# A change to a kernel

A Trainium2 kernel in Tile. Each change is traced through the code before it is run; then its result is given, and at the end why.

## The inputs

From the reference program:

~~~python
D_MODEL = 1024
BATCH = 1
SEQ = 2048
DEPTH = 1
EXPAND = 2
D_MIX = EXPAND * D_MODEL
GROUP_W = D_MIX // 2
RET_HEADS = 8
RET_HEAD_DIM = GROUP_W // RET_HEADS
CHUNK = 128
ROPE_THETA = 10000.0
POOL_WINDOWS = (2, 4, 8, 16)
N_POOL = len(POOL_WINDOWS)
POOL_C = GROUP_W // N_POOL
N_PROJ = 6
EPS = 1e-6
kernel_name = "hybrid_retention_pool_parallel_heads"
_drawn_inputs = setup_inputs
def setup_inputs(seed: int = 0) -> dict:
    key = jax.random.key(seed)
    ks = jax.random.split(key, 10)
    x = jax.random.normal(ks[0], (BATCH, SEQ, D_MODEL), jnp.float32)
    offs = jax.random.randint(ks[1], (BATCH, 1), 0, 1024, dtype=jnp.int32)
    positions = (offs + jnp.arange(SEQ, dtype=jnp.int32)[None, :]).astype(jnp.int32)
    w_in = jax.random.normal(ks[2], (DEPTH, D_MODEL, N_PROJ * GROUP_W), jnp.float32) * D_MODEL ** -0.5
    w_out = jax.random.normal(ks[3], (DEPTH, D_MIX, D_MODEL), jnp.float32) * D_MIX ** -0.5
    pool_w = jax.random.normal(ks[4], (DEPTH, N_POOL, POOL_C, POOL_C), jnp.float32) * POOL_C ** -0.5
    pool_scale = 1.0 + 0.1 * jax.random.normal(ks[5], (DEPTH, GROUP_W), jnp.float32)
    ret_norm_g = 1.0 + 0.02 * jax.random.normal(ks[6], (DEPTH, GROUP_W), jnp.float32)
    pre_norm_g = 1.0 + 0.02 * jax.random.normal(ks[7], (DEPTH, D_MODEL), jnp.float32)
    post_norm_g = 1.0 + 0.02 * jax.random.normal(ks[8], (DEPTH, D_MODEL), jnp.float32)
    return {"x": x, "positions": positions, "w_in": w_in, "w_out": w_out,
            "pool_w": pool_w, "pool_scale": pool_scale, "ret_norm_g": ret_norm_g,
            "pre_norm_g": pre_norm_g, "post_norm_g": post_norm_g}
def setup_inputs(seed=0):
    import zlib
    import numpy as np
    out = dict(_drawn_inputs(seed))
    spreads = {}
    factors = {}
    for name, (base, spread) in spreads.items():
        noise = np.random.default_rng([zlib.crc32(name.encode()), seed]).standard_normal(out[name].shape)
        drawn = base * np.exp(spread * noise) if base else spread * noise
        out[name] = __import__('jax').numpy.asarray(drawn.astype(out[name].dtype))
    for name, factor in factors.items():
        out[name] = (out[name] * factor).astype(out[name].dtype)
    return out
~~~

## The kernel

This version passes the check below.

~~~python
import math
from contextlib import ExitStack
import numpy as np
import concourse.bass as bass
import concourse.tile as tile
from concourse import mybir
from concourse._compat import with_exitstack
F32 = mybir.dt.float32
F32R = mybir.dt.float32r
I32 = mybir.dt.int32
AF = mybir.ActivationFunctionType
ALU = mybir.AluOpType
P = 128
SEQ = 2048
DM = 1024
KT = DM // P
KH = KT // 2
BLK = 512
NBLK = SEQ // BLK
CPB = BLK // P
HEADS = 8
HD = 128
FT = 16
EPS = 1e-6
NX, NXH, NT = 13, 6, 16
WINDOWS = (2, 4, 8, 16)
HIST = 16
MAGIC = 12582912.0
RSQRT_SEED = 1597463007.0
PI_SAFE = 3.1415925
GAMMAS = [1.0 - 2.0 ** (-5.0 - h) for h in range(HEADS)]
C_ID, C_TRI, C_G2, C_EPS, C_CNT, C_INVF, C_SGN, C_HPI = 0, 128, 256, 264, 272, 336, 337, 338
C_W = 339
def _two_pi_parts():
    rest = 2.0 * math.pi
    parts = []
    for _ in range(3):
        m, e = math.frexp(rest)
        part = math.ldexp(math.floor(m * 256.0), e - 8)
        parts.append(part)
        rest -= part
    parts.append(float(np.float32(rest)))
    return parts
def _constants():
    c = np.zeros((P, C_W), np.float64)
    idx = np.arange(P, dtype=np.float64)
    c[:, C_ID:C_ID + P] = np.eye(P)
    c[:, C_TRI:C_TRI + P] = idx[:, None] <= idx[None, :]
    for h, g in enumerate(GAMMAS):
        c[:, C_G2 + h] = g ** (P - 1.0 - idx) * HD ** -0.5
        c[:, C_EPS + h] = EPS * g ** (-2.0 * (idx + 1.0))
    for i, w in enumerate(WINDOWS):
        c[:, C_CNT + i * HIST:C_CNT + (i + 1) * HIST] = 1.0 / np.minimum(np.arange(HIST) + 1.0, w)
    half = HD // 2
    expo = -(np.arange(half, dtype=np.float32) / np.float32(half))
    c[:, C_INVF] = np.tile(10000.0 ** expo.astype(np.float64), 2)
    c[:, C_SGN] = np.where(idx < half, -1.0, 1.0)
    c[:, C_HPI] = math.pi / 2.0
    return c.astype(np.float32)
PRODUCTS = {1: ("a", True), 6: ("b", True), 2: ("a", False), 5: ("c", True), 7: ("b", False),
            4: ("b", False), 3: ("c", False)}
@with_exitstack
def layer_kernel(ctx: ExitStack, tc: tile.TileContext, x, xt, pos, wt, wut, wo, pw, cols, postg, const, out):
    nc = tc.nc
    kp = ctx.enter_context(tc.tile_pool(name="kp", bufs=1))
    res = ctx.enter_context(tc.tile_pool(name="res", bufs=1))
    wp = ctx.enter_context(tc.tile_pool(name="wp", bufs=1))
    tmp = ctx.enter_context(tc.tile_pool(name="tmp", bufs=1))
    sml = ctx.enter_context(tc.tile_pool(name="sml", bufs=3))
    ps = ctx.enter_context(tc.tile_pool(name="ps", bufs=1, space=bass.MemoryType.PSUM))
    dr = ctx.enter_context(tc.tile_pool(name="dr", bufs=1, space=bass.MemoryType.DRAM))
    warm = kp.tile([P, 1], F32, name="warm")
    nc.vector.memset(warm, 0.0)
    nc.scalar.activation(out=warm, in_=warm, func=AF.Silu)
    cst = kp.tile([P, C_W], F32, name="cst")
    col = kp.tile([P, 3 * KT], F32, name="col")
    ones = kp.tile([P, P], F32, name="ones")
    ident = cst[:, C_ID:C_ID + P]
    tri4 = cst[:, C_TRI:C_TRI + P].unsqueeze(1).broadcast_to([P, CPB, P])
    wf = [dr.tile([P, DM], F32, name=f"wf{f}", tag=f"wf{f}") for f in range(KT)]
    yd = [dr.tile([P, FT, BLK], F32, name=f"yd{b}", tag=f"yd{b}") for b in range(NBLK)]
    part = [dr.tile([P, DM], F32, name=f"part{s}", tag=f"part{s}") for s in range(SEQ // P)]
    state = [kp.tile([P, HD], F32, name=f"state{h}", tag=f"state{h}") for h in range(HEADS)]
    hist = [kp.tile([P, HIST], F32, name=f"hist{f}", tag=f"hist{f}") for f in range(KT)]
    def X(name):
        return wp.tile([P, BLK], F32, name=name, tag="x", bufs=NX)
    def XH(name):
        return wp.tile([P, BLK], F32, name=name, tag="xh", bufs=NXH)
    def T(name):
        return tmp.tile([P, BLK + HIST], F32, name=name, tag="t", bufs=NT)
    def acc(name):
        return ps.tile([P, BLK], F32, name=name, tag="acc", bufs=4)
    def rps(name):
        return ps.tile([P, BLK], F32, name=name, tag="rt", bufs=4)
    def r32(ap):
        return ap.bitcast(F32R)
    def rsqrt(v, n, name):
        y = sml.tile([P, n], F32, name=f"y_{name}", tag=f"rsy{n}")
        t = sml.tile([P, n], F32, name=f"t_{name}", tag=f"rst{n}")
        nc.vector.tensor_scalar(out=y.bitcast(I32), in0=v.bitcast(I32), scalar1=-0.5, scalar2=RSQRT_SEED,
                                op0=ALU.mult, op1=ALU.add)
        for _ in range(3):
            nc.vector.scalar_tensor_tensor(out=t, in0=y, scalar=-0.5, in1=v, op0=ALU.mult, op1=ALU.mult)
            nc.vector.tensor_tensor(out=t, in0=t, in1=y, op=ALU.mult)
            nc.vector.scalar_tensor_tensor(out=y, in0=t, scalar=1.5, in1=y, op0=ALU.add, op1=ALU.mult)
        return y
    def split(hi, lo, val, eng=None):
        nc.scalar.copy(out=r32(hi), in_=val)
        (eng or nc.vector).tensor_tensor(out=r32(lo), in0=val, in1=hi, op=ALU.subtract)
    slots = []
    def slot():
        if slots:
            for stage in slots.pop(0):
                stage()
    def later(i, stage):
        while len(slots) <= i:
            slots.append([])
        slots[i].append(stage)
    class Resident:
        def __init__(self, n):
            self.n, self.raw, self.hi, self.lo = n, {}, {}, {}
        def tile(self, name):
            return res.tile([P, DM], F32, name=f"{name}_{self.n}", tag="rl", bufs=15)
        def pair(self, name):
            return [self.tile(f"{name}_{q}") for q in range(2)]
        def at(self, p, j):
            s = slice((j % 2) * BLK, (j % 2 + 1) * BLK)
            return r32(self.hi[p][j // 2][:, s]), r32(self.lo[p][j // 2][:, s])
        def combine(self, b11, b12, b21, b22):
            def op(eng, name, a, b, alu):
                t = self.pair(name)
                for q in range(2):
                    if b is b12 or a is b12:
                        for j in range(2):
                            s = slice(j * BLK, (j + 1) * BLK)
                            aa = a[2 * q + j] if a is b12 else a[q][:, s]
                            bb = b[2 * q + j] if b is b12 else b[q][:, s]
                            eng.tensor_tensor(out=t[q][:, s], in0=aa, in1=bb, op=alu)
                    else:
                        eng.tensor_tensor(out=t[q], in0=a[q], in1=b[q], op=alu)
                return t
            t1 = op(nc.gpsimd, "t1", b11, b12, ALU.subtract)
            t2 = op(nc.vector, "t2", b22, t1, ALU.add)
            self.split(1, b11)
            t4 = op(nc.vector, "t4", b21, t2, ALU.subtract)
            self.split(6, t2)
            t3 = op(nc.gpsimd, "t3", b12, b22, ALU.subtract)
            self.split(2, b21)
            self.split(5, t1)
            self.split(7, t3)
            self.split(4, t4, nc.gpsimd)
            self.split(3, b22)
        def split(self, p, val, eng=None):
            self.hi[p], self.lo[p] = [], []
            for q in range(2):
                hi = res.tile([P, DM], F32, name=f"rh{p}{q}_{self.n}", tag="rh", bufs=14)
                lo = self.tile(f"rl{p}{q}")
                split(hi, lo, val[q], eng)
                self.hi[p].append(hi)
                self.lo[p].append(lo)
    def load_h(r, b0, b1):
        b11 = r.pair("b11")
        b12 = [X(f"b12_{r.n}_{j}") for j in range(KH)]
        for q in range(2):
            nc.sync.dma_start(out=b11[q], in_=xt[b0, q])
            for j in range(2):
                nc.sync.dma_start(out=b12[2 * q + j], in_=xt[b1, q][:, j * BLK:(j + 1) * BLK])
        b22, b21 = r.pair("b22"), r.pair("b21")
        for q in range(2):
            nc.sync.dma_start(out=b22[q], in_=xt[b1, 2 + q])
        for q in range(2):
            nc.sync.dma_start(out=b21[q], in_=xt[b0, 2 + q])
        return b11, b12, b21, b22
    def resident_h(r, loaded, b0, b1):
        b11, b12, b21, b22 = loaded
        def scale(ap, k, b):
            nc.vector.scalar_tensor_tensor(out=ap, in0=ap, scalar=col[:, k:k + 1], in1=rb[b],
                                           op0=ALU.mult, op1=ALU.mult)
        half = [slice(j * BLK, (j + 1) * BLK) for j in range(2)]
        for j in range(KH):
            scale(b11[j // 2][:, half[j % 2]], j, b0)
            scale(b12[j], j, b1)
        for t, b in ((b22, b1), (b21, b0)):
            for j in range(KH):
                scale(t[j // 2][:, half[j % 2]], KH + j, b)
        r.combine(b11, b12, b21, b22)
    def resident_o(n, f0):
        r = Resident(n)
        def load(name, f, c0):
            t = r.pair(name)
            for q in range(2):
                nc.sync.dma_start(out=t[q].rearrange("p (f c) -> p f c", f=2),
                                  in_=wo[f + 2 * q:f + 2 * q + 2, :, c0:c0 + BLK].rearrange("f p c -> p f c"))
            return t
        b11 = load("b11", f0, 0)
        b12 = [X(f"b12_{n}_{j}") for j in range(KH)]
        for j in range(KH):
            nc.sync.dma_start(out=b12[j], in_=wo[f0 + j, :, BLK:2 * BLK])
        b22 = load("b22", f0 + KH, BLK)
        b21 = load("b21", f0 + KH, 0)
        r.combine(b11, b12, b21, b22)
        return r
    class Unit:
        def __init__(self, name, quads, uses):
            self.name, self.quads, self.uses = name, quads, uses
            self.op, self.bank = {}, {}
        def load(self):
            self.raw = {}
            for q in ("21", "22", "11", "12"):
                t = X(f"a{q}_{self.name}")
                view = self.quads[q]
                dst = t if len(view.shape) == 2 else t.rearrange("p (f t) -> p f t", f=KH)
                nc.sync.dma_start(out=dst, in_=view)
                self.raw[q] = t
        def add(self, k, a, b, eng):
            t = X(f"s{k}_{self.name}")
            eng.tensor_tensor(out=t, in0=a, in1=b, op=ALU.add)
            self.raw[k] = t
        def split(self, p, k, eng=None):
            hi, lo = XH(f"h{p}_{self.name}"), X(f"l{p}_{self.name}")
            split(hi, lo, self.raw.pop(k), eng)
            self.op[p] = (hi, lo)
        def prep(self, i):
            raw = self.raw
            if i == 0:
                self.add("S1", raw["21"], raw["22"], nc.gpsimd)
                self.add("S3", raw["11"], raw["21"], nc.gpsimd)
            elif i == 1:
                self.add("S2", raw["S1"], raw["11"], nc.vector)
                self.split(1, "11")
            elif i == 2:
                self.add("S4", raw["S2"], raw["12"], nc.gpsimd)
                self.split(6, "S2")
            elif i == 3:
                self.split(2, "12")
            elif i == 4:
                self.split(5, "S1")
            elif i == 5:
                self.split(7, "S3")
            elif i == 7:
                self.split(4, "22", nc.gpsimd)
            elif i == 8:
                self.split(3, "S4")
        def product(self, p, r):
            bank, opens = PRODUCTS[p]
            if opens:
                self.bank[bank] = acc(f"{bank}_{self.name}")
            o = self.bank[bank]
            whi, wlo = self.op.pop(p)
            for j in range(KH):
                ws = slice(j * P, (j + 1) * P)
                wh, wl = r32(whi[:, ws]), r32(wlo[:, ws])
                mh, ml = r.at(p, j)
                more = {"skip_group_check": not opens}
                nc.tensor.matmul(o, wh, mh, start=opens and j == 0, stop=False, **more)
                nc.tensor.matmul(o, wh, ml, start=False, stop=False, **more)
                nc.tensor.matmul(o, wl, mh, start=False, stop=j == KH - 1, **more)
            n = self.name
            if p == 1:
                self.x1 = T(f"x1_{n}")[:, :BLK]
                nc.scalar.copy(out=self.x1, in_=o)
            elif p == 6:
                nc.vector.tensor_tensor(out=o, in0=o, in1=self.x1, op=ALU.subtract)
                self.u2 = T(f"u2_{n}")[:, :BLK]
                nc.scalar.copy(out=self.u2, in_=o)
            elif p == 2:
                self.uses["11"](o, True)
            elif p == 5:
                self.x5 = T(f"x5_{n}")[:, :BLK]
                nc.scalar.copy(out=self.x5, in_=o)
            elif p == 7:
                def c22(dst):
                    nc.vector.tensor_tensor(out=dst, in0=o, in1=self.x5, op=ALU.subtract)
                self.uses["22"](c22, False)
            elif p == 4:
                self.uses["21"](o, True)
            elif p == 3:
                def c12(dst):
                    nc.vector.tensor_tensor(out=dst, in0=o, in1=self.u2, op=ALU.subtract)
                self.uses["12"](c12, False)
    def landed(c, in_psum, name):
        if in_psum:
            t = T(name)[:, :BLK]
            nc.scalar.copy(out=t, in_=c)
            return t
        t = T(name)[:, :BLK]
        c(t)
        return t
    def stats_rows(b, tiles):
        ss = sml.tile([P, 2 * CPB], F32, name=f"ss{b}", tag="ss", bufs=4)
        for st in range(CPB):
            for j in range(2):
                r = tiles(st, j)
                nc.sync.dma_start(out=r, in_=x[b * BLK + st * P:b * BLK + (st + 1) * P, j * BLK:(j + 1) * BLK])
                nc.scalar.activation(out=r, in_=r, func=AF.Square, accum_out=ss[:, 2 * st + j:2 * st + j + 1])
        return ss
    def first_stats(loaded):
        b11, b12, b21, b22 = loaded
        ss = rps("ss")
        n = 0
        for b, tiles in ((0, b11), (1, b12), (1, b22), (0, b21)):
            for j in range(KH):
                src = tiles[j] if tiles is b12 else tiles[j // 2][:, (j % 2) * BLK:(j % 2 + 1) * BLK]
                sq = T(f"sq{n}")[:, :BLK]
                nc.scalar.activation(out=sq, in_=src, func=AF.Square)
                for c in range(CPB):
                    nc.tensor.matmul(ss[:, CPB * b + c:CPB * b + c + 1], sq[:, c * P:(c + 1) * P], ones[:, 0:1],
                                     start=n == 0 and c == 0, stop=n == 4 * KH - 1 and c == CPB - 1,
                                     skip_group_check=True)
                n += 1
        return [ss[:, CPB * b:CPB * (b + 1)] for b in range(2)]
    def row_sums(b, ss):
        v = sml.tile([P, CPB], F32, name=f"rs{b}", tag="rs")
        s2 = ss.rearrange("p (s j) -> p s j", j=2)
        nc.vector.tensor_tensor(out=v, in0=s2[:, :, 0], in1=s2[:, :, 1], op=ALU.add)
        return v
    def scale_h(b, ss):
        v = sml.tile([P, CPB], F32, name=f"ms{b}", tag="ms")
        nc.vector.tensor_scalar(out=v, in0=ss, scalar1=1.0 / DM, scalar2=EPS, op0=ALU.mult, op1=ALU.add)
        rs = rsqrt(v, CPB, f"h{b}")
        dg = T(f"dg{b}")
        dg3 = dg[:, :BLK].rearrange("p (s t) -> p s t", s=CPB)
        nc.vector.tensor_tensor(out=dg3, in0=ident.unsqueeze(1).broadcast_to([P, CPB, P]),
                                in1=rs.unsqueeze(2).broadcast_to([P, CPB, P]), op=ALU.mult)
        return dg
    rb = {}
    def spread_h(b, dg):
        o = rps(f"rb{b}")
        nc.tensor.matmul(o, ones, dg[:, :BLK], start=True, stop=True)
        rb[b] = T(f"rb{b}")[:, :BLK]
        nc.vector.tensor_copy(out=rb[b], in_=o)
    tabs = {}
    def tables(b):
        pi = T(f"pos{b}")[:, :BLK].bitcast(I32)
        nc.sync.dma_start(out=pi, in_=pos[:, b * BLK:(b + 1) * BLK].broadcast_to([P, BLK]))
        ang, kk = T(f"ang{b}")[:, :BLK], T(f"kk{b}")[:, :BLK]
        nc.vector.tensor_scalar(out=ang, in0=pi, scalar1=cst[:, C_INVF:C_INVF + 1], scalar2=None, op0=ALU.mult)
        nc.vector.tensor_scalar(out=kk, in0=ang, scalar1=1.0 / (2.0 * math.pi), scalar2=MAGIC,
                                op0=ALU.mult, op1=ALU.add)
        nc.vector.tensor_scalar(out=kk, in0=kk, scalar1=MAGIC, scalar2=None, op0=ALU.subtract)
        for c in _two_pi_parts():
            nc.vector.scalar_tensor_tensor(out=ang, in0=kk, scalar=-c, in1=ang, op0=ALU.mult, op1=ALU.add)
        nc.vector.tensor_scalar(out=ang, in0=ang, scalar1=PI_SAFE, scalar2=-PI_SAFE, op0=ALU.min, op1=ALU.max)
        cs = tmp.tile([P, BLK], F32, name=f"cos{b}", tag="cos", bufs=2)
        sn = tmp.tile([P, BLK], F32, name=f"sin{b}", tag="sin", bufs=2)
        nc.scalar.activation(out=sn, in_=ang, func=AF.Sin, scale=cst[:, C_SGN:C_SGN + 1])
        nc.scalar.activation(out=kk, in_=ang, func=AF.Abs)
        nc.scalar.activation(out=cs, in_=kk, func=AF.Sin, scale=-1.0, bias=cst[:, C_HPI:C_HPI + 1])
        tabs[b] = cs, sn
    def rope(c, in_psum, b, name):
        o = T(f"rot_{name}")[:, :BLK]
        if in_psum:
            p = c
        else:
            c(o)
            p = o
        sw = T(f"sw_{name}")[:, :BLK]
        nc.scalar.copy(out=sw[0:64, :], in_=p[64:128, :])
        nc.scalar.copy(out=sw[64:128, :], in_=p[0:64, :])
        nc.vector.tensor_tensor(out=o, in0=p, in1=tabs[b][0], op=ALU.mult)
        nc.gpsimd.tensor_tensor(out=sw, in0=sw, in1=tabs[b][1], op=ALU.mult)
        nc.vector.tensor_tensor(out=o, in0=o, in1=sw, op=ALU.add)
        return o
    chunks = [slice(c * P, (c + 1) * P) for c in range(CPB)]
    class Head:
        def __init__(self, h, b):
            self.h, self.b, self.n = h, b, f"{h}_{b}"
            self.gam = GAMMAS[h] ** P
        def scores(self):
            n = self.n
            tp = rps(f"kt{n}")
            for c in chunks:
                nc.tensor.transpose(out=tp[:, c], in_=self.k[:, c], identity=ident)
            sp = rps(f"sp{n}")
            for c in chunks:
                nc.tensor.matmul(sp[:, c], self.k[:, c], self.q[:, c], start=True, stop=True)
            self.kn = T(f"kn{n}")[:, :BLK]
            nc.scalar.copy(out=self.kn, in_=tp)
            self.sT = T(f"sT{n}")[:, :BLK]
            nc.vector.scalar_tensor_tensor(out=self.sT.rearrange("p (c t) -> p c t", c=CPB),
                                           in0=sp.rearrange("p (c t) -> p c t", c=CPB),
                                           scalar=1.0 / self.gam, in1=tri4, op0=ALU.mult, op1=ALU.mult)
        def values(self):
            tp = rps(f"vt{self.n}")
            for c in chunks:
                nc.tensor.transpose(out=tp[:, c], in_=self.vT[:, c], identity=ident)
            self.v = T(f"vn{self.n}")[:, :BLK]
            nc.vector.tensor_scalar(out=self.v, in0=tp, scalar1=cst[:, C_G2 + self.h:C_G2 + self.h + 1],
                                    scalar2=None, op0=ALU.mult)
        def states(self):
            n, b, h = self.n, self.b, self.h
            kv = rps(f"kv{n}")
            self.r = [state[h]]
            n_kv = CPB - 1 if b == NBLK - 1 else CPB
            for i in range(n_kv):
                c = chunks[i]
                nc.tensor.matmul(kv[:, c], self.kn[:, c], self.v[:, c], start=True, stop=True)
            for i in range(CPB - 1):
                r = tmp.tile([P, HD], F32, name=f"r{n}_{i}", tag="r", bufs=6)
                if i == 0 and b == 0:
                    nc.vector.tensor_copy(out=r, in_=kv[:, chunks[i]])
                else:
                    nc.vector.scalar_tensor_tensor(out=r, in0=self.r[-1], scalar=self.gam, in1=kv[:, chunks[i]],
                                                   op0=ALU.mult, op1=ALU.add)
                self.r.append(r)
            self.last = kv[:, chunks[-1]] if n_kv == CPB else None
        def outputs(self):
            n, b, h = self.n, self.b, self.h
            op = rps(f"op{n}")
            for i, c in enumerate(chunks):
                first = b == 0 and i == 0
                nc.tensor.matmul(op[:, c], self.sT[:, c], self.v[:, c], start=True, stop=first)
                if not first:
                    nc.tensor.matmul(op[:, c], self.q[:, c], self.r[i], start=False, stop=True)
            if self.last is not None:
                nc.vector.scalar_tensor_tensor(out=state[h], in0=self.r[CPB - 1], scalar=self.gam, in1=self.last,
                                               op0=ALU.mult, op1=ALU.add)
            bst = sml.tile([P, CPB, 6], F32, name=f"bst{n}", tag="bst")
            mv = sml.tile([P, CPB, 2], F32, name=f"mv{n}", tag="mv")
            for i, c in enumerate(chunks):
                nc.vector.bn_stats(out=bst[:, i, :], in_=op[:, c])
                nc.vector.bn_aggr(out=mv[:, i, :], in_=bst[:, i, :])
            var = sml.tile([P, CPB], F32, name=f"var{n}", tag="var")
            nc.vector.tensor_scalar(out=var, in0=mv[:, :, 1], scalar1=cst[:, C_EPS + h:C_EPS + h + 1],
                                    scalar2=None, op0=ALU.add)
            rs = rsqrt(var, CPB, f"o{n}")
            self.on = T(f"on{n}")[:, :BLK]
            for i, c in enumerate(chunks):
                nc.vector.tensor_scalar(out=self.on[:, c], in0=op[:, c], scalar1=mv[:, i, 0:1],
                                        scalar2=rs[:, i:i + 1], op0=ALU.subtract, op1=ALU.mult)
        def gated(self):
            tp = rps(f"ot{self.n}")
            for c in chunks:
                nc.tensor.transpose(out=tp[:, c], in_=self.on[:, c], identity=ident)
            nc.vector.scalar_tensor_tensor(out=self.sg, in0=tp, scalar=col[:, KT + self.h:KT + self.h + 1],
                                           in1=self.sg, op0=ALU.mult, op1=ALU.mult)
            nc.gpsimd.dma_start(out=yd[self.b][:, self.h, :], in_=self.sg)
    def w_quads(f1, f2):
        lo, hi = slice(0, BLK), slice(BLK, 2 * BLK)
        return {"11": f1[:, lo], "12": f1[:, hi], "21": f2[:, lo], "22": f2[:, hi]}
    def head_units(h, b0, b1):
        p0, p1 = Head(h, b0), Head(h, b1)
        def q0(c, i):
            p0.q = rope(c, i, b0, f"q{p0.n}")
        def q1(c, i):
            p1.q = rope(c, i, b1, f"q{p1.n}")
        def k0(c, i):
            p0.k = rope(c, i, b0, f"k{p0.n}")
        def k1(c, i):
            p1.k = rope(c, i, b1, f"k{p1.n}")
        def q1_last(c, i):
            q1(c, i)
            later(1, p0.scores)
            later(3, p1.scores)
        def silu(p, c, i):
            p.sg = T(f"sg{p.n}")[:, :BLK]
            if not i:
                c(p.sg)
                c = p.sg
            nc.scalar.activation(out=p.sg, in_=c, func=AF.Silu)
        def v0(c, i):
            p0.vT = landed(c, i, f"vT{p0.n}")
            later(1, p0.values)
            later(2, p0.states)
            later(4, p0.outputs)
            later(7, p0.gated)
        def v1(c, i):
            p1.vT = landed(c, i, f"vT{p1.n}")
            later(1, p1.values)
            later(2, p1.states)
            later(4, p1.outputs)
            later(7, p1.gated)
        def g0(c, i):
            silu(p0, c, i)
        def g1(c, i):
            silu(p1, c, i)
        return [Unit(f"qk{h}_{b0}", w_quads(wt[h], wt[HEADS + h]), {"11": q0, "12": q1_last, "21": k0, "22": k1}),
                Unit(f"vg{h}_{b0}", w_quads(wt[2 * HEADS + h], wt[3 * HEADS + h]),
                     {"11": v0, "12": v1, "21": g0, "22": g1})]
    def pool_unit(f, b0, b1):
        g = f // 2
        win, E = WINDOWS[g], BLK + HIST
        sg, ub = {}, {}
        def gate(b):
            def use(c, i):
                t = T(f"gp{f}_{b}")[:, :BLK]
                if not i:
                    c(t)
                    c = t
                nc.scalar.activation(out=t, in_=c, func=AF.Silu)
                sg[b] = t
                mix(b)
            return use
        def values(b):
            def use(c, i):
                u = T(f"ub{f}_{b}")
                nc.vector.tensor_copy(out=u[:, :HIST], in_=hist[f])
                if i:
                    nc.scalar.copy(out=u[:, HIST:], in_=c)
                else:
                    c(u[:, HIST:])
                nc.vector.tensor_copy(out=hist[f], in_=u[:, BLK:])
                ub[b] = u
                mix(b)
            return use
        def mix(b):
            if b not in sg or b not in ub:
                return
            n, u = f"{f}_{b}", ub[b]
            src, step = u, 1
            while step < win:
                dst = T(f"w{n}_{step}")
                s0 = 2 * step - 1
                nc.gpsimd.tensor_tensor(out=dst[:, s0:], in0=src[:, s0:], in1=src[:, s0 - step:E - step], op=ALU.add)
                src, step = dst, 2 * step
            mx = T(f"mx{n}")[:, :BLK]
            nc.vector.scalar_tensor_tensor(out=mx, in0=src[:, HIST:], scalar=1.0 / win, in1=u[:, HIST:],
                                           op0=ALU.mult, op1=ALU.subtract)
            if b == 0:
                c0 = C_CNT + g * HIST
                nc.vector.tensor_tensor(out=mx[:, :HIST], in0=src[:, HIST:2 * HIST], in1=cst[:, c0:c0 + HIST],
                                        op=ALU.mult)
                nc.vector.tensor_tensor(out=mx[:, :HIST], in0=mx[:, :HIST], in1=u[:, HIST:2 * HIST],
                                        op=ALU.subtract)
            nc.vector.scalar_tensor_tensor(out=mx, in0=mx, scalar=col[:, 2 * KT + f:2 * KT + f + 1], in1=sg[b],
                                           op0=ALU.mult, op1=ALU.mult)
            nc.gpsimd.dma_start(out=yd[b][:, KT + f, :], in_=mx)
        return Unit(f"up{f}_{b0}", w_quads(wf[f], wt[4 * HEADS + f]),
                    {"11": values(b0), "12": values(b1), "21": gate(b0), "22": gate(b1)})
    pg = []
    def y_quads(s, f0):
        b, c0 = s // CPB, (s % CPB) * P
        return [yd[b][:, f0 + KH * k:f0 + KH * (k + 1), c0:c0 + P] for k in range(2)]
    def out_unit(s, f0, last):
        a1, a2 = y_quads(s, f0), y_quads(s + 1, f0)
        quads = {"11": a1[0], "12": a1[1], "21": a2[0], "22": a2[1]}
        rows = {"1": s, "2": s + 1}
        n = f"o{s}_{f0}"
        def place(t, q):
            j = int(q[1]) - 1
            return t[rows[q[0]]][:, j * BLK:(j + 1) * BLK]
        def store(q):
            def use(c, i):
                t = landed(c, i, f"pt{q}_{n}")
                nc.gpsimd.dma_start(out=place(part, q), in_=t)
            return use
        if not last:
            return Unit(n, quads, {q: store(q) for q in quads})
        o = {}
        s2 = sml.tile([P, 4], F32, name=f"s2_{n}", tag="s2")
        def total(q):
            def use(c, i):
                pt = T(f"pt{q}_{n}")[:, :BLK]
                nc.sync.dma_start(out=pt, in_=place(part, q))
                if i:
                    t = T(f"ot{q}_{n}")[:, :BLK]
                    nc.vector.tensor_tensor(out=t, in0=c, in1=pt, op=ALU.add)
                else:
                    t = landed(c, i, f"ot{q}_{n}")
                    nc.gpsimd.tensor_tensor(out=t, in0=t, in1=pt, op=ALU.add)
                o[q] = t
                k = 2 * (int(q[0]) - 1) + int(q[1]) - 1
                nc.scalar.activation(out=pt, in_=t, func=AF.Square, scale=1.0 / 32.0, accum_out=s2[:, k:k + 1])
                if len(o) == 4:
                    finish()
            return use
        def finish():
            v = sml.tile([P, 2], F32, name=f"ov{n}", tag="ov")
            s3 = s2.rearrange("p (s j) -> p s j", j=2)
            nc.vector.scalar_tensor_tensor(out=v, in0=s3[:, :, 0], scalar=EPS, in1=s3[:, :, 1],
                                           op0=ALU.add, op1=ALU.add)
            rs = rsqrt(v, 2, f"f{n}")
            for q in ("11", "22", "21", "12"):
                k, j = int(q[0]) - 1, int(q[1]) - 1
                t = o[q]
                row = rows[q[0]]
                xr = T(f"xr{q}_{n}")[:, :BLK]
                nc.sync.dma_start(out=xr, in_=x[row * P:(row + 1) * P, j * BLK:(j + 1) * BLK])
                nc.vector.scalar_tensor_tensor(out=t, in0=t, scalar=rs[:, k:k + 1], in1=pg[j],
                                               op0=ALU.mult, op1=ALU.mult)
                nc.gpsimd.tensor_tensor(out=t, in0=t, in1=xr, op=ALU.add)
                nc.sync.dma_start(out=out[row * P:(row + 1) * P, j * BLK:(j + 1) * BLK], in_=t)
        return Unit(n, quads, {q: total(q) for q in quads})
    def load_pool(g, tile):
        r, phi, plo = (tile(f"pw{k}{g}")[:, :BLK] for k in "rhl")
        nc.sync.dma_start(out=r, in_=pw[g])
        split(phi, plo, r, nc.gpsimd)
        return phi, plo
    def load_fold(g, dh, wide):
        n = f"{g}{dh}"
        if wide:
            r, hi, lo = (res.tile([P, DM], F32, name=f"wu{k}{n}", tag="rh", bufs=14) for k in "rhl")
            nc.sync.dma_start(out=r, in_=wut[2 * g + dh])
            split(hi, lo, r, nc.gpsimd)
            return [(hi[:, ct * BLK:(ct + 1) * BLK], lo[:, ct * BLK:(ct + 1) * BLK]) for ct in range(2)]
        out = []
        for ct in range(2):
            r, hi, lo = (T(f"wu{k}{n}{ct}")[:, :BLK] for k in "rhl")
            nc.sync.dma_start(out=r, in_=wut[2 * g + dh][:, ct * BLK:(ct + 1) * BLK])
            split(hi, lo, r, nc.gpsimd)
            out.append((hi, lo))
        return out
    def fold_pool_weights(g, dh, pool, w):
        phi, plo = pool
        fold = [T(f"wf{g}{j}{dh}")[:, :BLK] for j in range(2)]
        for kk in range(2):
            o = acc(f"wf{g}_{dh}{kk}")
            for e in range(2):
                for ct in range(2):
                    whi, wlo = w[ct]
                    d0 = (2 * kk + e) * P
                    ds = slice(d0, d0 + P)
                    cs = slice(ct * 256, (ct + 1) * 256)
                    oe = o[:, e * 256:(e + 1) * 256]
                    nc.tensor.matmul(oe, r32(whi[:, ds]), r32(phi[:, cs]), start=(ct == 0), stop=False)
                    nc.tensor.matmul(oe, r32(whi[:, ds]), r32(plo[:, cs]), start=False, stop=False)
                    nc.tensor.matmul(oe, r32(wlo[:, ds]), r32(phi[:, cs]), start=False, stop=(ct == 1))
            for j in range(2):
                nc.scalar.copy(out=fold[j][:, kk * 256:(kk + 1) * 256].rearrange("p (e c) -> p e c", e=2),
                               in_=o.rearrange("p (e c) -> p e c", e=2)[:, :, j * P:(j + 1) * P])
        for j in range(2):
            nc.gpsimd.dma_start(out=wf[2 * g + j][:, dh * BLK:(dh + 1) * BLK], in_=fold[j])
    def mixer_units(b0, b1, lead):
        units = []
        pool = [pool_unit(f, b0, b1) for f in range(KT)]
        for h in range(HEADS):
            units += head_units(h, b0, b1)
            if h >= lead:
                units.append(pool.pop(0))
        return units + pool
    nc.vector.memset(ones, 1.0)
    for f in range(KT):
        nc.vector.memset(hist[f], 0.0)
    def first():
        pools = {0: load_pool(0, X)}
        wide = {(0, dh): load_fold(0, dh, True) for dh in range(2)}
        nc.sync.dma_start(out=cst, in_=const)
        nc.sync.dma_start(out=col, in_=cols)
        r = Resident(0)
        raws = load_h(r, 0, 1)
        line[0][2].load()
        ss = first_stats(raws)
        for dh in range(2):
            fold_pool_weights(0, dh, pools[0], wide[0, dh])
        for b in range(2):
            spread_h(b, scale_h(b, ss[b]))
        pools[1] = load_pool(1, T)
        resident_h(r, raws, 0, 1)
        for k in range(6):
            line[0][2].prep(k)
        tables(0)
        tables(1)
        for g in range(1, 4):
            if g > 1:
                pools[g] = load_pool(g, T)
            for dh in range(2):
                fold_pool_weights(g, dh, pools[g], load_fold(g, dh, False))
        return r
    def second():
        r = Resident(1)
        resident_h(r, load_h(r, 2, 3), 2, 3)
        return r
    def third():
        for j, tag in enumerate(("cos", "sin")):
            t = tmp.tile([P, BLK], F32, name=f"pg{j}", tag=tag, bufs=2)
            nc.sync.dma_start(out=t, in_=postg[:, j * BLK:(j + 1) * BLK].broadcast_to([P, BLK]))
            pg.append(t)
        return resident_o(2, 0)
    def stats_next(b):
        ss = stats_rows(b, lambda st, j: T(f"xs{b}_{st}{j}")[:, :BLK])
        later(4, lambda: spread_h(b, scale_h(b, row_sums(b, ss))))
    NS = SEQ // P
    phases = [
        (first, mixer_units(0, 1, 2)),
        (second, mixer_units(2, 3, 2)),
        (third, [out_unit(s, 0, False) for s in range(0, NS, 2)]),
        (lambda: resident_o(3, KT), [out_unit(s, KT, True) for s in range(0, NS, 2)]),
    ]
    extra = {(0, len(phases[0][1]) - 2): {0: lambda: stats_next(2), 3: lambda: stats_next(3)},
             (0, len(phases[0][1]) - 1): {2: lambda: tables(2), 4: lambda: tables(3)}}
    line = [(ph, i, u) for ph, (_, units) in enumerate(phases) for i, u in enumerate(units)]
    for n, (ph, i, u) in enumerate(line):
        nxt = line[n + 1][2] if n + 1 < len(line) else None
        same = nxt is not None and line[n + 1][0] == ph
        if i == 0:
            r = phases[ph][0]()
            nxt.load()
            u.product(1, r)
        for at, p in enumerate((6, 2, 5, 7, 1, 4, 3)):
            if p != 1:
                u.product(p, r)
            elif same:
                nxt.product(1, r)
            slot()
            extra.get((ph, i), {}).get(at, lambda: None)()
            if at < 2:
                u.prep(7 + at)
            if nxt is not None:
                if at < 6:
                    nxt.prep(at)
                elif same and n + 2 < len(line):
                    line[n + 2][2].load()
    while slots:
        slot()
def kernel(x, positions, w_in, w_out, pool_w, pool_scale, ret_norm_g, pre_norm_g, post_norm_g):
    import concourse.bacc as _bacc
    from concourse.bass_utils import run_bass_kernel_spmd as _run
    c = np.ascontiguousarray
    xs = np.asarray(x).reshape(SEQ, DM)
    win = np.asarray(w_in).reshape(DM, 6, DM)
    xt = xs.reshape(NBLK, BLK, KT // 2, 2, P).transpose(0, 2, 4, 3, 1).reshape(NBLK, KT // 2, P, DM)
    sel = win[:, [0, 1, 2, 3, 5], :].reshape(KT, P, 5, HEADS, HD)
    wt = sel.transpose(2, 3, 1, 0, 4).reshape(5 * HEADS, P, DM)
    wut = win[:, 4, :].reshape(2, BLK, 4, 2, P).transpose(2, 0, 4, 3, 1).reshape(KT, P, DM)
    pw = np.asarray(pool_w).reshape(4, 2, P, 256).transpose(0, 2, 1, 3).reshape(4, P, BLK)
    cols = np.concatenate([np.asarray(a).reshape(KT, P).T for a in (pre_norm_g, ret_norm_g, pool_scale)], axis=1)
    arrays = {
        "x": c(xs), "xt": c(xt), "pos": c(np.asarray(positions).reshape(1, SEQ)), "wt": c(wt),
        "wut": c(wut),
        "wo": c(np.asarray(w_out).reshape(FT, P, DM)), "pw": c(pw), "cols": c(cols),
        "postg": c(np.asarray(post_norm_g).reshape(1, DM)), "const": _constants(),
    }
    nc = _bacc.Bacc("TRN2", target_bir_lowering=False, num_devices=1)
    arrays = {f"in_{k}": a for k, a in arrays.items()}
    args = [nc.dram_tensor(k, a.shape, mybir.dt.from_np(a.dtype), kind="ExternalInput").ap()
            for k, a in arrays.items()]
    args.append(nc.dram_tensor("out_0", (SEQ, DM), F32, kind="ExternalOutput").ap())
    with tile.TileContext(nc) as tc:
        layer_kernel(tc, *args)
    r = _run(nc, [arrays], core_ids=[0])
    return r.results[0]["out_0"].reshape(1, SEQ, DM)
~~~

## The check

Each version is built for the chip and then run in the instruction-level simulator with its race detector on. The run must end, and the outputs must be finite and agree with the reference within bounds. A version can fail by a data race, a semaphore race, a deadlock, NaN or inf, wrong values, a read of memory that it has not written, or a refusal by the build. The simulator fills memory that was never written with NaN and refuses most reads of bytes that still belong to an earlier tile. Tile gives a tile its slot at its first write; tiles of one tag take their slots in the order in which the code first writes them, while other ready work may be reordered; a deadlock over slots is found when the kernel is built. The race detector takes semaphore waits and drains, with what follows from them, as order. Queue order serves between TensorE's matmuls and transposes, except in the row-tile case below; on another engine it does not order a compute instruction's write after an earlier compute instruction's read, whatever the distance. It also counts as data races, when nothing orders them, two engines on one PSUM bank and 32-partition quadrant, reads included; two matmuls from different row tiles of one tiling mode into one bank and quadrant; and two Pool instructions in which different Q7 cores both read or both write the same 16 partitions, the cores being counted from each operand's start partition. A wait on an engine's compute instruction covers its earlier compute instructions. Most reads of SBUF or PSUM bytes last written under another tensor's name are refused, padding included.

## Change 1, to the kernel above

~~~diff
--- before.py
+++ after.py
@@ -296,18 +296,19 @@
         return ss
     def first_stats(loaded):
         b11, b12, b21, b22 = loaded
-        ss = rps("ss")
-        n = 0
+        ss, total = rps("ss"), {}
         for b, tiles in ((0, b11), (1, b12), (1, b22), (0, b21)):
             for j in range(KH):
                 src = tiles[j] if tiles is b12 else tiles[j // 2][:, (j % 2) * BLK:(j % 2 + 1) * BLK]
-                sq = T(f"sq{n}")[:, :BLK]
+                sq = T(f"sq{b}_{j}")[:, :BLK]
                 nc.scalar.activation(out=sq, in_=src, func=AF.Square)
-                for c in range(CPB):
-                    nc.tensor.matmul(ss[:, CPB * b + c:CPB * b + c + 1], sq[:, c * P:(c + 1) * P], ones[:, 0:1],
-                                     start=n == 0 and c == 0, stop=n == 4 * KH - 1 and c == CPB - 1,
-                                     skip_group_check=True)
-                n += 1
+                if b in total:
+                    nc.vector.tensor_tensor(out=sq, in0=sq, in1=total[b], op=ALU.add)
+                total[b] = sq
+        for b in (1, 0):
+            for c in range(CPB):
+                nc.tensor.matmul(ss[:, CPB * b + c:CPB * b + c + 1], total[b][:, c * P:(c + 1) * P], ones[:, 0:1],
+                                 start=True, stop=True)
         return [ss[:, CPB * b:CPB * (b + 1)] for b in range(2)]
     def row_sums(b, ss):
         v = sml.tile([P, CPB], F32, name=f"rs{b}", tag="rs")
@@ -581,25 +582,22 @@
                 nc.gpsimd.tensor_tensor(out=t, in0=t, in1=xr, op=ALU.add)
                 nc.sync.dma_start(out=out[row * P:(row + 1) * P, j * BLK:(j + 1) * BLK], in_=t)
         return Unit(n, quads, {q: total(q) for q in quads})
-    def load_pool(g, tile):
-        r, phi, plo = (tile(f"pw{k}{g}")[:, :BLK] for k in "rhl")
+    def load_pool(g):
+        r = T(f"pwr{g}")[:, :BLK]
         nc.sync.dma_start(out=r, in_=pw[g])
-        split(phi, plo, r, nc.gpsimd)
+        return r
+    def load_fold(g, dh):
+        r = res.tile([P, DM], F32, name=f"wur{g}{dh}", tag="rh", bufs=14)
+        nc.sync.dma_start(out=r, in_=wut[2 * g + dh])
+        return r
+    def split_pool(g, r, eng):
+        phi, plo = (T(f"pw{k}{g}")[:, :BLK] for k in "hl")
+        split(phi, plo, r, eng)
         return phi, plo
-    def load_fold(g, dh, wide):
-        n = f"{g}{dh}"
-        if wide:
-            r, hi, lo = (res.tile([P, DM], F32, name=f"wu{k}{n}", tag="rh", bufs=14) for k in "rhl")
-            nc.sync.dma_start(out=r, in_=wut[2 * g + dh])
-            split(hi, lo, r, nc.gpsimd)
-            return [(hi[:, ct * BLK:(ct + 1) * BLK], lo[:, ct * BLK:(ct + 1) * BLK]) for ct in range(2)]
-        out = []
-        for ct in range(2):
-            r, hi, lo = (T(f"wu{k}{n}{ct}")[:, :BLK] for k in "rhl")
-            nc.sync.dma_start(out=r, in_=wut[2 * g + dh][:, ct * BLK:(ct + 1) * BLK])
-            split(hi, lo, r, nc.gpsimd)
-            out.append((hi, lo))
-        return out
+    def split_fold(g, dh, r, eng):
+        hi, lo = (res.tile([P, DM], F32, name=f"wu{k}{g}{dh}", tag="rh", bufs=14) for k in "hl")
+        split(hi, lo, r, eng)
+        return [(hi[:, ct * BLK:(ct + 1) * BLK], lo[:, ct * BLK:(ct + 1) * BLK]) for ct in range(2)]
     def fold_pool_weights(g, dh, pool, w):
         phi, plo = pool
         fold = [T(f"wf{g}{j}{dh}")[:, :BLK] for j in range(2)]
@@ -632,29 +630,33 @@
     for f in range(KT):
         nc.vector.memset(hist[f], 0.0)
     def first():
-        pools = {0: load_pool(0, X)}
-        wide = {(0, dh): load_fold(0, dh, True) for dh in range(2)}
         nc.sync.dma_start(out=cst, in_=const)
+        raw_p, raw_w = {0: load_pool(0)}, {}
+        raw_w[0, 0], raw_w[0, 1] = load_fold(0, 0), load_fold(0, 1)
         nc.sync.dma_start(out=col, in_=cols)
+        tables(0)
         r = Resident(0)
         raws = load_h(r, 0, 1)
-        line[0][2].load()
+        for g in range(1, 4):
+            raw_p[g] = load_pool(g)
+            for dh in range(2):
+                raw_w[g, dh] = load_fold(g, dh)
+        def fold(g, eng):
+            pool = split_pool(g, raw_p[g], eng)
+            for dh in range(2):
+                fold_pool_weights(g, dh, pool, split_fold(g, dh, raw_w[g, dh], eng))
+        fold(0, nc.vector)
+        tables(1)
         ss = first_stats(raws)
-        for dh in range(2):
-            fold_pool_weights(0, dh, pools[0], wide[0, dh])
+        fold(1, nc.gpsimd)
         for b in range(2):
             spread_h(b, scale_h(b, ss[b]))
-        pools[1] = load_pool(1, T)
+        fold(2, nc.gpsimd)
+        line[0][2].load()
+        fold(3, nc.gpsimd)
         resident_h(r, raws, 0, 1)
         for k in range(6):
             line[0][2].prep(k)
-        tables(0)
-        tables(1)
-        for g in range(1, 4):
-            if g > 1:
-                pools[g] = load_pool(g, T)
-            for dh in range(2):
-                fold_pool_weights(g, dh, pools[g], load_fold(g, dh, False))
         return r
     def second():
         r = Resident(1)
~~~

### Trace

1. Hunks in order.
 - `first_stats`: squares are summed on VectorE into `total[b]`, then eight single matmuls go into PSUM tile `ss` (tag "rt"); touches tag "t".
 - `load_pool`/`load_fold` now only DMA raw data (tags "t" and "rh"); `split_pool`/`split_fold` make hi/lo in "t" and "rh". The X slots for pool 0 and the narrow T path are gone.
 - `first()` is reordered: `cst` first, `tables(0)` before `load_h`, all raw weights early, `fold(0..3)` interleaved with stats, `spread_h` and the unit load.

2. Values of `first_stats`. Each `sq` is [128 features, 512 tokens]. For b=0 the list visits b11 (j=0..3) and b21 (j=0..3); for b=1, b12 and b22. First trip: b=0, j=0 sets `total[0]`. Second trip: `out=sq, in0=sq, in1=total[0]`, then `total[0]=sq`. Last trip, b=0 j=3 of b21: the eighth square is added. Eight chunks of 128 make 1024 features, so `total[b]` holds per-partition sums, and the matmul with `ones[:, 0:1]` sums partitions into [128 tokens, 1]. Column `CPB*b+c` matches the returned slice `ss[:, 4b:4b+4]`. The loop order (1, 0) changes no column. Values agree with the former sum apart from rounding.

3. Does `start=True` on eight columns of one bank lose anything? The Trainium skill's PSUM page says first_mm clears bits, not data, over the bank. Each column here is one complete matmul with `stop=True`, so no later matmul accumulates onto a cleared column. Columns 0..7 are all written before `scale_h` reads them; VectorE's read is a later access to the same tile, ordered by Tile. Closed.

4. Names: `sq{b}_{j}` occurs twice, once for b11 and again for b21 (likewise b12/b22). Are these one tile? Each `T(...)` call makes a new tile object under tag "t"; a default name comes from the variable in a loop, so repeated names are ordinary. The in-place add reads the new tile and the older object. Its two SBUF inputs both start at partition 0, so quadrants agree.

5. Slots of tag "t" (16). First writes: pwr0 (1); pos0, ang0, kk0 (2-4); pwr1, pwr2, pwr3 (5-7); pwh0, pwl0 (8, 9); four `wf0..` fold tiles (10-13); pos1, ang1, kk1 (14-16). The 17th is the first `sq`. Still needed later: pwr1..pwr3 only. Slots of pwr0, the tables tiles, pwh0/pwl0 and the fold tiles are released by instructions earlier in the code. In the stats loop at most `total[0]`, `total[1]` and the new `sq` are live besides: 6 of 16.

6. Does slot choice by rotation trap the 21st request on pwr1? In the passing code `load_pool(1, T)` takes pwr1, pwh1, pwl1, followed by 6 table tiles, 6 tiles of `load_fold(1,0)` and then fold tiles; the sixteenth request after pwh1 falls before `fold_pool_weights(1, 1, ...)`, which still reads it. A ring would have closed a cycle there; slots therefore come from whatever is free. Closed.

7. Rest of "t": fold(1) needs pwh1, pwl1 and four fold tiles, beside `total[0..1]`, pwr2, pwr3. Then dg0, rb0, dg1, rb1; rb0 and rb1 stay until `resident_h`. fold(2) and fold(3) add at most six at a time plus pwr3. The worst sum is about 10. No request depends on a later release.

8. Slots of "rh" (14): eight raw `wur` tiles, then h00, l00, h01, l01 (9-12), h10, l10 (13, 14). The next, h11, needs a release: wur00 was last read by `split_fold(0, 0, ...)`, earlier in code. Before h11, live tiles are wur11, wur20, wur21, wur30, wur31, plus h10/l10. For fold(3) dh=1: wur31, h31, l31 and lately h30, l30. `Resident.split` later asks for 14 hi tiles; by then every weight tile's last reader is a preceding matmul of `fold_pool_weights`. Closed without a cycle.

9. Slots of "x" (13): `load_h` takes b12 (4), `line[0][2].load()` four more, to 8. `resident_h` runs before `prep(k)`, so b12's readers in `combine` precede. prep 0: S1, S3 (10); prep 1: S2, l1 (12); prep 2: S4 (13), l6 needs a release, given by b12 or a21. "xh" takes h1, h6, h2, h5, h7: five of six. "rl": six raw as before, then the unchanged `combine`.

10. PSUM: `ss` holds one "rt" bank across fold(1), which uses "acc" with 4 buffers; `spread_h` takes one "rt" bank at a time. Each `acc` tile of a fold is drained by `nc.scalar.copy` into `fold[j]` before its release. No bank is shared by two live tiles.

11. Readiness. `tables(0)` reads `cst[:, C_INVF...]`, written by the DMA now issued first; "cos" and "sin" have two buffers each, filled by tables(0) and tables(1). `scale_h` reads `ident` from cst; `resident_h` reads `col`, loaded before. `ones` is set before `first()`. `line` is bound before `phases[ph][0]()` runs.

12. Operands of the splits: `fold(0, nc.vector)` puts the subtraction on VectorE, SBUF to SBUF; the others use GpSimd, SBUF only. hi and lo are still written through `r32`. `split_fold` returns `[ct*BLK:(ct+1)*BLK]` slices, the layout the wide path had, and `whi[:, ds]` reaches 512 columns. Every Pool operand starts at partition 0 over 128 partitions, so cores keep their own partitions.

13. DRAM `wf` is still written by `nc.gpsimd.dma_start` in each fold, all eight half-pairs (g 0..3, dh 0..1), before any pool unit loads `wf[f]`; `mixer_units` reaches the first pool unit after several others. Tile tracks those tiles.

14. Weighing: no step ends in a fault. The riskiest new access is the long-held raw weights in "t" and "rh" while later tiles queue for slots; `fold(g, eng)` following in code order, with at most about 10 of 16 and 14 of 14 having earlier releases, closes it. The forecast is that the check passes.

Verdict before the run: it passes the check (chance of passing: 92 in 100).

### Result

The version passed the check. It also gave the right result on a Trainium2 chip.

## Why change 1 passed

A near version deadlocked:

~~~text
DeadlockException: Deadlock detected!
Tile h3_qk0_0_831 (needed by I-833, InstTensorCopy from kernel.py::108) is waiting for a slot of tag 'xh' of pool 'wp' (bufs=6); all of that tag's slots are held by h1_qk0_0_663, h2_qk0_0_673, h4_qk0_0_804, h5_qk0_0_677, h6_qk0_0_669, h7_qk0_0_681.
Tile rh40_0_561 (needed by I-563, InstTensorCopy from kernel.py::108) is waiting for a slot of tag 'rh' of pool 'res' (bufs=14); all of that tag's slots are held by rh10_0_511, rh11_0_515, rh20_0_537, rh21_0_541, rh50_0_545, rh51_0_549, rh60_0_523, rh61_0_527, rh70_0_553, rh71_0_557, wur20_195, wur21_197, wur30_201, wur31_203.
[cut]
~~~

From that version to this one:

~~~diff
--- before.py
+++ after.py
@@ -649,13 +649,13 @@
         tables(1)
         ss = first_stats(raws)
+        fold(1, nc.gpsimd)
         for b in range(2):
             spread_h(b, scale_h(b, ss[b]))
-        fold(1, nc.gpsimd)
+        fold(2, nc.gpsimd)
         line[0][2].load()
+        fold(3, nc.gpsimd)
         resident_h(r, raws, 0, 1)
-        fold(2, nc.gpsimd)
         for k in range(6):
             line[0][2].prep(k)
-        fold(3, nc.gpsimd)
         return r
     def second():
~~~

The weak place is tag "rh" with `bufs=14`. The change loads eight raw weight tiles `wur` early, and `Resident.split` later asks for 14 `hi` tiles (seven products, two each), so no weight tile may still hold a slot by then. `fold(3, nc.gpsimd)` standing before `resident_h(r, raws, 0, 1)` closes it: every fold's splits and matmuls precede the first of those 14 requests.

The near version ran `fold(2, ...)` after `resident_h` and `fold(3, ...)` after the `prep` loop. The message shows `rh40_0_561` waiting while the slots are held by ten `rh` tiles (products 1, 6, 2, 5, 7) and `wur20`, `wur21`, `wur30`, `wur31`: 10 + 4 = 14. Those raw tiles are freed only by `split_fold`, whose `hi` and `lo` come from the same tag and are first written after `rh40`. That is a cycle.

The wait of `h3_qk0_0_831` is likely its consequence: the unit's `acc` banks come after those of the late folds in code order, so no product could free `h1`.

The deciding rule is Tile's slot order, one tag being first written in code order; the message shows the count. The earlier kernel was protected because its raw weights for groups 1 to 3 used `T(...)` tiles loaded immediately before use, and only group 0 used "rh".

The trace in hindsight. The forecast was right. Step 8 decided it: 14 `hi` tiles requested after all folds. One detail there is false: "every weight tile's last reader is a preceding matmul of `fold_pool_weights`". The raw `wur` tiles are last read by the `tensor_tensor` subtraction in `split`; only `hi` and `lo` are read by matmuls. The conclusion stands, since that subtraction also precedes `resident_h`. The counts recompute: the 17th "t" request is the first `sq`, "x" reaches 13 at S4, and "xh" reaches five of six. Step 14 did not name the placement of `fold(3, ...)` before `resident_h`. The pass settles the slot doubts of steps 5 to 9.

To carry over. When loads into a shared tag are hoisted, check that the code which frees those tiles, including any same-tag tiles it must write first, stands before a later consumer that asks for all the tag's slots.
